# A change to a kernel

A Trainium2 kernel in Tile. Each change is traced through the code before it is run; then its result is given, and at the end why.

## The inputs

From the reference program:

~~~python
D_MODEL = 1024
BATCH = 1
SEQ = 1024
DEPTH = 1
CHUNK = 64
N_META = 16
Q_BLOCK = 128
D_CONV = 512
CONV_WIDTH = 31
N_HEADS = 8
QK_NOPE = 64
QK_ROPE = 32
V_HEAD = 64
D_ATTN = N_HEADS * V_HEAD
Q_LORA = 384
KV_LORA = 256
ROPE_THETA = 10000.0
D_MIX = D_CONV + D_ATTN
D_IN = 2 * D_CONV + Q_LORA + KV_LORA + QK_ROPE
D_FF = 2816
FFN_CONV_WIDTH = 3
EPS = 1e-6
NEG = -1e30
kernel_name = 'hymba_conformer_mla_convffn_block'
_first_inputs = setup_inputs
_narrow_inputs = setup_inputs
~~~

The reference program's inputs, by name, type and shape:

~~~text
x: float32 [1, 1024, 1024]
meta_tokens: float32 [16, 1024]
mix_norm_g: float32 [1, 1024]
w_in: float32 [1, 1024, 1696]
q_norm_g: float32 [1, 384]
w_uq: float32 [1, 384, 768]
kv_norm_g: float32 [1, 256]
w_ukv: float32 [1, 256, 1024]
conv_w: float32 [1, 31, 512]
conv_b: float32 [1, 512]
conv_ln_g: float32 [1, 512]
conv_ln_b: float32 [1, 512]
conv_out_g: float32 [1, 512]
attn_out_g: float32 [1, 512]
w_out: float32 [1, 1024, 1024]
ffn_norm_g: float32 [1, 1024]
w_ffn_up: float32 [1, 1024, 5632]
ffn_conv_w: float32 [1, 3, 5632]
ffn_conv_b: float32 [1, 5632]
w_ffn_down: float32 [1, 2816, 1024]
final_norm_g: float32 [1024]
~~~

## The kernel

This version passes the check below. Parts that the changes do not touch are left out, as marked.

~~~python
from contextlib import ExitStack
import numpy as np
import concourse.bass as bass
import concourse.tile as tile
from concourse import mybir
from concourse.masks import make_identity
from concourse._compat import with_exitstack
F32 = mybir.dt.float32
F32R = mybir.dt.float32r
I32 = mybir.dt.int32
AF = mybir.ActivationFunctionType
ALU = mybir.AluOpType
AX = mybir.AxisListType
PSUM = bass.MemoryType.PSUM
DRAM = bass.MemoryType.DRAM
P = 128
D = 1024
SEQ = 1024
NMETA = 16
T = NMETA + SEQ
TP = T + 16
Q0 = 14
NQ = T - Q0
CHUNK = 64
DC = 512
NTAP = 31
H = 8
DN = 64
DR = 32
DV = 64
QL = 384
KL = 256
FF = 2816
NFF = FF // P
EPS = 1e-6
NEG = -(2.0 ** 100)
SCALE = float((DN + DR) ** -0.5)
ROPE_THETA = 10000.0
NPAGES = 43
KT = [(0, 80)] + [(80 + 128 * i, 128) for i in range(7)] + [(976, 80)]
KG = [(0, 3), (3, 6), (6, 9)]
QT = [(16 + 128 * j, 128) for j in range(8)]
BLK = [(14, 336), (336, 720), (720, 1040)]
UNITS = [
    [(14, 336), (336, 720), (720, 1040)],
    [(80, 560), (560, 1040)],
    [(208, 620), (620, 1040)],
    [(336, 720), (720, 1040)],
    [(464, 720), (720, 1040)],
    [(592, 1040)],
    [(720, 1040)],
    [(848, 1040)],
    [(912, 1040)],
]
UCH = [(0, 342), (342, 684), (684, 1026)]
def mask_rows():
    pos = np.arange(TP)
    chunk = np.where(pos < NMETA, 0, 1 + (pos - NMETA) // CHUNK)
    real = pos < T
    qrows, krows = [], []
    for c in range(16):
        qrows.append(chunk == c)
        krows.append(chunk == c + 1)
    for qc, kc in (((3,), (4, 5)), ((9,), (10, 11)), ((14, 15), (16,))):
        qrows.append(np.isin(chunk, qc))
        krows.append(np.isin(chunk, kc))
    qm = np.where(np.array(qrows) & real, np.float32(NEG), np.float32(0)).astype(np.float32)
    km = (np.array(krows + [np.ones(TP, bool)]) & real).astype(np.float32)
    return qm, km
NMASK = 19
RM = DN + DR + NMASK
def rope_tables():
    inv_freq = (1.0 / (np.float32(ROPE_THETA) ** (np.arange(0, DR, 2, dtype=np.float32) / np.float32(DR)))).astype(np.float32)
    ang = np.arange(TP, dtype=np.float32)[:, None] * inv_freq[None, :]
    return np.cos(ang).astype(np.float32), np.sin(ang).astype(np.float32)
@with_exitstack
def block_kernel(ctx: ExitStack, tc: tile.TileContext, a: dict, out: bass.AP):
    nc = tc.nc
    V, S, G, PE, SY = nc.vector, nc.scalar, nc.gpsimd, nc.tensor, nc.sync
    cpool = ctx.enter_context(tc.tile_pool(name="consts", bufs=1))
    pages = ctx.enter_context(tc.tile_pool(name="pages", bufs=NPAGES))
    tiny = ctx.enter_context(tc.tile_pool(name="tiny", bufs=16))
    psum = ctx.enter_context(tc.tile_pool(name="psum", bufs=8, space=PSUM))
    dram = ctx.enter_context(tc.tile_pool(name="dram", bufs=1, space=DRAM))
    front = ExitStack()
    small = front.enter_context(tc.tile_pool(name="small", bufs=2))
    make = ExitStack()
    early = make.enter_context(tc.tile_pool(name="early", bufs=3))
    prob = []
    back = []
    cnt = [0]
    def nm(s):
        cnt[0] += 1
        return f"{s}_{cnt[0]}"
    def page(name, shape, dt=F32):
        return pages.tile(shape, dt, name=nm(name), tag="pg")
    def aux(name, shape, dt=F32):
        if not back:
            return page(name, shape, dt)
        return back[0].tile(shape, dt, name=nm(name), tag="aux")
    def halfpage(name, shape):
        return small.tile(shape, F32, name=nm(name), tag="half", bufs=1)
    def ea(name, tag, shape):
        return early.tile(shape, F32, name=nm(name), tag=tag)
    def pb(name, tag, shape, dt=F32):
        return prob[0].tile(shape, dt, name=nm(name), tag=tag, bufs=3 if tag == "p32" else 4)
    def ti(name, n=16):
        return tiny.tile([P, n], F32, name=nm(name), tag="ti")
    def bank(name):
        return psum.tile([P, 512], F32, name=nm(name), tag="b")
    def f(x):
        return x.bitcast(F32)
    ident = cpool.tile([P, P], F32, name="ident")
    make_identity(nc, ident)
    cosq = cpool.tile([P, 9, 16], F32, name="cosq")
    mixT = cpool.tile([P, 8], F32, name="mixT")
    sinq = cpool.tile([P, 9, 16], F32, name="sinq")
    krall = early.tile([P, 9, 2, 16], F32, name="krall", bufs=1)
    G.memset(krall, 0.0)
    latT = cpool.tile([P, 5], F32, name="latT")
    outT = cpool.tile([P, 8], F32, name="outT")
    convw = cpool.tile([P, 4, NTAP + 1], F32, name="convw")
    convc = cpool.tile([P, 4, 15], F32, name="convc")
    ffnw = cpool.tile([P, 2 * NFF, 4], F32, name="ffnw")
    def transpose(dst, src, n):
        PE.transpose(out=dst, in_=src, identity=ident[:n, :n])
    def mm3(ps, terms, first=True, last=True):
        n = len(terms)
        for i, (wh, wl, xh, xl) in enumerate(terms):
            PE.matmul(ps, lhsT=wh, rhs=xh, start=(first and i == 0), stop=False)
            PE.matmul(ps, lhsT=wh, rhs=xl, start=False, stop=False)
            PE.matmul(ps, lhsT=wl, rhs=xh, start=False, stop=(last and i == n - 1))
    def split_ps(hi, lo, ps):
        S.activation(hi, ps, AF.Copy)
        V.tensor_tensor(lo, ps, f(hi), ALU.subtract)
    epst = cpool.tile([P, 1], F32, name="epst")
    G.memset(epst, EPS)
    def rsqrt(r, ss, scale, w, n=P, eps=EPS, root=False, eng=V):
        v, t = ti("v", w)[:n], ti("t", w)[:n]
        if root:
            S.activation(t, ss, AF.Sqrt, scale=scale, bias=epst[:n])
            V.reciprocal(r, t)
        else:
            i = ti("i", w)[:n]
            V.tensor_scalar(v, ss, scale, eps, ALU.mult, ALU.add)
            V.tensor_scalar(i.bitcast(I32), v.bitcast(I32), 1, None, ALU.logical_shift_right)
            V.tensor_scalar(r.bitcast(I32), i.bitcast(I32), -1, 0x5F3759DF, ALU.mult, ALU.add)
        eng.tensor_scalar(v, ss, -0.5 * scale, -0.5 * eps, ALU.mult, ALU.add)
        for _ in range(1 if root else 3):
            if w == 1:
                V.scalar_tensor_tensor(t, r, r, v, ALU.mult, ALU.mult)
            else:
                eng.tensor_tensor(t, r, r, ALU.mult)
                eng.tensor_tensor(t, t, v, ALU.mult)
            if eng is V:
                V.scalar_tensor_tensor(r, t, 1.5, r, ALU.add, ALU.mult)
            else:
                eng.tensor_scalar(t, t, 1.5, None, ALU.add)
                eng.tensor_tensor(r, t, r, ALU.mult)
    w_in_k = a["w_in"].rearrange("(k p) c -> p k c", p=P)
    queue, ready = [], {}
    def want(key, src, shape):
        queue.append((key, src, shape))
    for m in range(4):
        want(("g", m), a["w_ag"][4 + m], [P, 8, P])
        want(("a", m), a["w_ag"][m], [P, 8, P])
    for k0 in (0, 3, 6):
        kk = min(3, 8 - k0)
        want(("kv", k0), w_in_k[:, k0:k0 + kk, 2 * DC + QL:], [P, kk, KL + DR])
    for k0 in (0, 2, 4, 6):
        want(("cq", k0), w_in_k[:, k0:k0 + 2, 2 * DC:2 * DC + QL], [P, 2, QL])
        want("uqr", a["w_uqr"].rearrange("(k p) c -> p k c", p=P), [P, 3, 256])
    uqn = a["w_uqn"].rearrange("(k p) c -> p k c", p=P)
    want(("uqn", 0), uqn[:, :, :256], [P, 3, 256])
    want("uk", a["w_uk"].rearrange("(k p) c -> p k c", p=P), [P, 2, 512])
    want(("uqn", 1), uqn[:, :, 256:], [P, 3, 256])
    want("uv", a["w_uv"].rearrange("(k p) c -> p k c", p=P), [P, 2, 512])
    for k in range(8):
        want(("out", k), a["w_out"][k * P:(k + 1) * P], [P, D])
    for i in range(NFF):
        want(("up", i), a["w_up"][i], [P, 8, P])
        want(("up", NFF + i), a["w_up"][NFF + i], [P, 8, P])
    for half in range(2):
        for k in range(NFF):
            want(("down", half, k), a["w_down"][k * P:(k + 1) * P], [P, D])
    at = {key: i for i, (key, _, _) in enumerate(queue)}
    loaded, issued, raws = [0], [0], {}
    def load(upto):
        while loaded[0] < min(upto, len(queue)):
            key, src, shape = queue[loaded[0]]
            loaded[0] += 1
            raws[key] = aux("raw", shape)
            SY.dma_start(out=raws[key], in_=src)
    def fetch(upto, eng=None):
        while issued[0] < min(upto, len(queue)):
            key, src, shape = queue[issued[0]]
            issued[0] += 1
            load(issued[0])
            raw = raws.pop(key)
            new = aux if key == ("up", 2 * NFF - 1) else page
            wh, wl = new("wh", shape, F32R), new("wl", shape, F32R)
            if key[0] == "out":
                V.tensor_scalar(raw, raw, outT[:, key[1]:key[1] + 1], None, ALU.mult)
            if eng is None:
                S.activation(wh, raw, AF.Copy)
            else:
                eng.tensor_copy(wh, raw)
            G.tensor_tensor(wl, raw, f(wh), ALU.subtract)
            ready[key] = (wh, wl)
    def weight(key, ahead=3):
        fetch(at[key] + 1 + ahead)
        return ready[key]
    def load_x(i):
        pos, n = KT[i]
        xt = page("xt", [P, D])
        if i == 0:
            SY.dma_start(out=xt[:NMETA], in_=a["meta_tokens"])
            SY.dma_start(out=xt[NMETA:80], in_=a["x"][0:64])
        elif i == 8:
            G.memset(xt[64:80], 0.0)
            SY.dma_start(out=xt[:64], in_=a["x"][960:1024])
        else:
            SY.dma_start(out=xt, in_=a["x"][pos - NMETA:pos - NMETA + n])
        return xt
    ACH = [(0, 336), (336, 720), (720, 1040)]
    accs = []
    def glu(m, c, u, ahead=3):
        gh, gl = weight(("g", m), ahead)
        ah, al = weight(("a", m), ahead)
        c0, c1 = ACH[c]
        w = c1 - c0
        pg_ = bank("pg")
        mm3(pg_[:, :w], [(gh[:, k], gl[:, k], nH[k][:, c0:c1], nL[k][:, c0:c1]) for k in range(8)])
        sg = ea("sg", "sg", [P, w])
        S.activation(sg, pg_[:, :w], AF.Sigmoid)
        pa = bank("pa")
        mm3(pa[:, :w], [(ah[:, k], al[:, k], nH[k][:, c0:c1], nL[k][:, c0:c1]) for k in range(8)])
        return V.tensor_tensor(u[:, 16 + c0:16 + c1], pa[:, :w], sg, ALU.mult).ins
    def glu_page():
        u = page("u", [P, TP])
        G.memset(u[:, :16], 0.0)
        return u
    def conv31(m, u):
        acc = page("acc", [P, NQ])
        accs.append(acc)
        n = NQ // 2
        even, odd = u[:, 0:TP:2], u[:, 1:TP:2]
        y0, y1 = acc[:, 0:NQ:2], acc[:, 1:NQ:2]
        d = halfpage("d", [P, TP // 2 - 1])
        V.tensor_scalar(y1, odd[:, 15:15 + n], convw[:, m, 30:31], convw[:, m, 31:32], ALU.mult, ALU.add)
        for k in range(15):
            V.scalar_tensor_tensor(y1, odd[:, k:k + n], convc[:, m, k:k + 1], y1, ALU.mult, ALU.add)
        V.tensor_tensor(d, even[:, 1:], odd[:, :TP // 2 - 1], ALU.subtract)
        V.tensor_tensor(even, even, odd, ALU.subtract)
        for k in range(16):
            V.scalar_tensor_tensor(y0, even[:, k:k + n], convw[:, m, 2 * k:2 * k + 1], y0 if k else y1, ALU.mult, ALU.add)
        for k in range(15):
            V.scalar_tensor_tensor(y1, d[:, k:k + n], convw[:, m, 2 * k + 1:2 * k + 2], y1, ALU.mult, ALU.add)
    nH, nL = [], []
    us = []
# ... lines 261 to 263 left out
    SY.dma_start(out=mixT, in_=a["mix_norm_gT"])
# ... lines 265 to 268 left out
    def stats_x(g):
        ss, xns = ti("ss", 3), []
        stats[g] = ss, xns
        if g == 2:
            G.memset(ss, 1.0)
        for j, i in enumerate(range(*KG[g])):
            n = KT[i][1]
            xn = page("xn", [P, D])
            xns.append(xn)
            S.activation(xn[:n], x_tiles[i][:n], AF.Square, accum_out=ss[:n, j:j + 1])
            yield
    stats = {}
    def norm_x(g):
        ss, xns = stats[g]
        r = ti("r", 3)
        rsqrt(r, ss, 1.0 / D, 3, root=(g == 1))
        for j, i in enumerate(range(*KG[g])):
            n = KT[i][1]
            V.tensor_scalar(xns[j][:n], x_tiles[i][:n], r[:n, j:j + 1], None, ALU.mult)
        return xns
    def norm_each(g):
        xns = []
        for i in range(*KG[g]):
            n = KT[i][1]
            xn, ss, r = page("xn", [P, D]), ti("ss", 1), ti("r", 1)
            S.activation(xn[:n], x_tiles[i][:n], AF.Square, accum_out=ss[:n])
            rsqrt(r[:n], ss[:n], 1.0 / D, 1, n, root=True)
            V.tensor_scalar(xn[:n], x_tiles[i][:n], r[:n], None, ALU.mult)
            xns.append(xn)
        return xns
# ... lines 299 to 321 left out
        for _ in stats_x(1):
# ... lines 323 to 326 left out
        for _ in range(2):
# ... lines 328 to 335 left out
    SY.dma_start(out=convw, in_=a["conv_wb"])
    SY.dma_start(out=cosq, in_=a["cos"].rearrange("(i p) c -> p i c", p=P))
    SY.dma_start(out=sinq, in_=a["sin"].rearrange("(i p) c -> p i c", p=P))
    SY.dma_start(out=latT, in_=a["lat_gT"])
    SY.dma_start(out=outT, in_=a["out_gT"])
    SY.dma_start(out=ffnw, in_=a["ffn_conv_wb"])
# ... lines 342 to 352 left out
    def glu3(c):
        if c == 0:
            us.append(glu_page())
        glu(3, c, us[-1])
        if c == 2:
            conv31(3, us[-1])
    def rope(dst, ps, i, n, g):
        ta = ea("ropea", "ta", [P, g, 2, 16])
        tb = ea("ropeb", "tb", [P, g, 2, 16])
        cb = cosq[:n, i, :].unsqueeze(1).unsqueeze(1).broadcast_to([n, g, 2, 16])
        sb = sinq[:n, i, :].unsqueeze(1).broadcast_to([n, g, 16])
        V.tensor_tensor(ta[:n], ps, cb, ALU.mult)
        V.tensor_tensor(tb[:n, :, 0, :], ps[:, :, 1, :], sb, ALU.mult)
        V.tensor_tensor(tb[:n, :, 1, :], ps[:, :, 0, :], sb, ALU.mult)
        G.tensor_tensor(dst[:, :, 0, :], ta[:n, :, 0, :], tb[:n, :, 0, :], ALU.subtract)
        G.tensor_tensor(dst[:, :, 1, :], ta[:n, :, 1, :], tb[:n, :, 1, :], ALU.add)
    class Latent:
        def __init__(self, name, width, step, extra):
            self.name, self.width, self.step, self.extra = name, width, step, extra
            self.tot = width + extra
            self.cH, self.cL = [], []
            self.work = {}
# ... lines 375 to 441 left out
    def rot_multiply(g, odd):
        rts = []
        wrh, wrl = weight("uqr", 4)
        for i in range(*KG[g]):
            pos, n = KT[i]
            ps = bank("pr")
            mm3(ps[:n, :256], [(cqH[k][:, pos:pos + n], cqL[k][:, pos:pos + n], wrh[:, k], wrl[:, k]) for k in range(3)])
            rt = ea("rt", "odd" if odd else "even", [P, 256])
            rope(rt[:n].rearrange("p (g x c) -> p g x c", g=H, x=2), ps[:n, :256].rearrange("p (g x c) -> p g x c", g=H, x=2), i, n, H)
            rts.append(rt)
        return rts
# ... lines 453 to 466 left out
    def rot(g, odd):
        rts[g] = rot_multiply(g, odd)
# ... lines 469 to 476 left out
    for i, step in enumerate(steps):
# ... lines 478 to 480 left out
    qmask_d = dram.tile([NMASK, TP], F32, name="qmask_d")
    kmask_d = dram.tile([NMASK + 1, TP], F32, name="kmask_d")
    SY.dma_start(out=qmask_d, in_=a["qmask"])
    SY.dma_start(out=kmask_d, in_=a["kmask"])
    qh_d = dram.tile([H, DN + DR, T], F32, name="qh_d")
    ql_d = dram.tile([H, DN + DR, T], F32, name="ql_d")
    kh_d = dram.tile([H, DN, TP], F32, name="kh_d")
    kl_d = dram.tile([H, DN, TP], F32, name="kl_d")
    krh_d = dram.tile([DR, TP], F32, name="krh_d")
    krl_d = dram.tile([DR, TP], F32, name="krl_d")
    SY.dma_start(out=krh_d, in_=f(kvH[2]))
    SY.dma_start(out=krl_d, in_=f(kvL[2]))
    mix_a_pages, mix_b_pages = {}, {}
    def mix_page(pages_, t, name):
        j = t // 2
        if j not in pages_:
            pages_[j] = page(name, [P, 2, DC] if t < 8 else [2, 1, DC])
        return pages_[j]
    def mixa(t):
        return mix_page(mix_a_pages, t, "mixa")[:P if t < 8 else 2, t % 2]
    def mixb(t):
        return mix_page(mix_b_pages, t, "mixb")[:P if t < 8 else 2, t % 2]
    first = []
# ... lines 504 to 517 left out
        SY.dma_start(out=f(kh)[DN:DN + DR], in_=krh_d)
        SY.dma_start(out=f(qh)[DN + DR:RM, Q0:T], in_=qmask_d[:, Q0:T])
        SY.dma_start(out=f(kh)[DN + DR:RM + 1], in_=kmask_d)
# ... lines 521 to 527 left out
        SY.dma_start(out=f(kl)[DN:], in_=krl_d)
        return qh, ql, kh, kl
    def spill_rotary():
        for h in range(2, H):
            q, r0 = h // 4, slice((h % 4) * DR, (h % 4 + 1) * DR)
            SY.dma_start(out=qh_d[h, DN:, Q0:T], in_=f(rqH[q])[r0, Q0:T])
            SY.dma_start(out=ql_d[h, DN:, Q0:T], in_=f(rqL[q])[r0, Q0:T])
    anchor = [None]
    def max_pass(tiles):
# ... lines 537 to 555 left out
        pt = bank("mt")
        PE.transpose(out=pt[:9, :P], in_=m, identity=ident)
        mr = small.tile([9, P], F32R, name=nm("mr"), tag="mr")
        S.activation(mr, pt[:9, :P], AF.Copy, scale=-1.0)
        SY.dma_start(out=f(qh)[RM:RM + 1, 16:T], in_=f(mr)[:8])
        shifts.append(SY.dma_start(out=f(qh)[RM:RM + 1, Q0:16], in_=f(mr)[8:9, :2]).ins)
    stream = [(h, i, c0, c1) for h in range(H) for i in range(9) for c0, c1 in UNITS[i]]
    LAST = (2, 5, 8)
    accb, oTs, probs = {}, {}, {}
    def score(u):
        h, i, c0, c1 = u
# ... lines 567 to 569 left out
        R = DN + DR
        ps = bank("st")
# ... lines 572 to 586 left out
    PLV = [4, 4, 4, 3, 3, 2, 2, 2]
    def weigh(u):
        h, i, c0, c1 = u
# ... lines 590 to 593 left out
        for b, (lo, hi) in enumerate(BLK):
# ... lines 595 to 604 left out
            if i == LAST[b]:
                if b == 0:
                    oTs[h] = page("oT", [DV + 1, TP])
                S.activation(oTs[h][:, lo:hi], accb[h, b][:DV + 1, :hi - lo], AF.Copy)
    def collect(h):
        oT = oTs.pop(h)
        for t0, t1 in ((0, 4), (4, 8), (8, 9)):
            pt = bank("ot")
            pv = pt.rearrange("p (t d) -> p t d", d=P)
            for t in range(t0, t1):
                q, n = (16 + 128 * t, P) if t < 8 else (Q0, 2)
                transpose(pv[:n, t - t0, :DV + 1], oT[:, q:q + n], DV + 1)
            n = P if t0 < 8 else 2
            rc = ti("rc", 4)
            V.reciprocal(rc[:n, :t1 - t0], pv[:n, :t1 - t0, DV])
            for t in range(t0, t1, 2):
                m = min(2, t1 - t)
                dst = mix_page(mix_b_pages, t, "mixb")[:n, :m, h * DV:(h + 1) * DV]
                V.tensor_tensor(dst, pv[:n, t - t0:t - t0 + m, :DV], rc[:n, t - t0:t - t0 + m].unsqueeze(2).broadcast_to([n, m, DV]), ALU.mult)
    def pair(pr):
        for kind in ((1, 0) if pr == 0 else (0, 1)):
            if kind == 0:
                wh, wl = weight(("uqn", pr // 2), 1)
                o = (pr % 2) * P
                terms = [(wh[:, k, o:o + P], wl[:, k, o:o + P], cqH[k], cqL[k]) for k in range(3)]
                chunks = [(14, 356), (356, 698), (698, 1040)]
            else:
                wh, wl = weight("uk", 1)
                o = pr * P
                terms = [(wh[:, k, o:o + P], wl[:, k, o:o + P], kvH[k], kvL[k]) for k in range(2)]
                chunks = [(0, 352), (352, 704), (704, 1056)]
            sh, sl = page("sh", [P, TP], F32R), page("sl", [P, TP], F32R)
            for c0, c1 in chunks:
                ps = bank("pq")
                mm3(ps[:, :c1 - c0], [(w0, w1, xh[:, c0:c1], xl[:, c0:c1]) for w0, w1, xh, xl in terms])
                split_ps(sh[:, c0:c1], sl[:, c0:c1], ps[:, :c1 - c0])
                yield
            if pr == 0:
                first.insert(0, (sh, sl))
            elif pr == 3:
                late.append((kind, sh, sl))
            else:
                spill(pr, kind, sh, sl)
    late, shifts = [], []
    def spill(pr, kind, sh, sl):
        for j in range(2):
            h, rows = 2 * pr + j, slice(j * DN, (j + 1) * DN)
            if kind == 0:
                SY.dma_start(out=qh_d[h, :DN, Q0:T], in_=f(sh)[rows, Q0:T])
                SY.dma_start(out=ql_d[h, :DN, Q0:T], in_=f(sl)[rows, Q0:T])
            else:
                SY.dma_start(out=kh_d[h], in_=f(sh)[rows])
                SY.dma_start(out=kl_d[h], in_=f(sl)[rows])
    order = [8, 0, 1, 2, 3, 4, 5, 6, 7]
    def conv_branch():
        lng = page("lng", [P, D])
        SY.dma_start(out=lng[:, :DC], in_=a["conv_ln_g"].partition_broadcast(P))
        SY.dma_start(out=lng[:, DC:], in_=a["conv_ln_b"].partition_broadcast(P))
        mv, rv = ti("mv", 18), ti("rv", 9)
        mvv = mv.rearrange("p (t c) -> p t c", c=2)
        G.memset(mv, 1.0)
        for t in order:
            q, n = (2 + 128 * t, P) if t < 8 else (0, 2)
            y = mixa(t)
            pt = bank("ut")
            for c in range(4):
                transpose(pt[:n, c * P:(c + 1) * P], accs[c][:, q:q + n], P)
            st = ti("st", 6)
            V.bn_stats(st[:n], pt[:n])
            V.bn_aggr(mvv[:n, t], st[:n])
            V.scalar_tensor_tensor(y, pt[:n], mvv[:n, t, 0:1], lng[:n, :DC], ALU.subtract, ALU.mult)
            yield
        rsqrt(rv, mvv[:, :, 1], 1.0, 9)
        yield
        for t in order:
            n = P if t < 8 else 2
            y = mixa(t)
            V.scalar_tensor_tensor(y, y, rv[:n, t:t + 1], lng[:n, DC:], ALU.mult, ALU.add)
            th = page("th", [P, DC])
            S.activation(th[:n], y, AF.Tanh, scale=0.5)
            V.scalar_tensor_tensor(y, th[:n], 1.0, y, ALU.add, ALU.mult)
            yield
    h_d = dram.tile([SEQ, D], F32, name="h_d")
    KP = [(0, 3), (3, 6), (6, 8)]
    n2H, n2L = [None] * 3, [None] * 3
    def mix_part(t, g, mH, mL):
        n = P if t < 8 else 2
        y = (mixb if g else mixa)(t)
        pt = bank("mt")
        pv = pt.rearrange("p (k c) -> p k c", c=P)
        for k in range(4):
            transpose(pv[:, k, :n], y[:, k * P:(k + 1) * P], n)
        ks = slice(4 * g, 4 * g + 4)
        if t == 8:
            split_ps(mH[:, ks, :n], mH[:, ks, LOW:LOW + n], pv[:, :, :n])
        else:
            split_ps(mH[:, ks], mL[:, ks], pv)
    mixes = {}
    LOW = 32
    ra, rb = ti("ra", 9), ti("rb", 9)
    def branch_norm(r, mix, eps):
        ss = ti("ss", 9)
        G.memset(ss, 1.0)
        for t in order:
            n = P if t < 8 else 2
            j = halfpage("junk", [P, DC])
            S.activation(j[:n], mix(t), AF.Square, accum_out=ss[:n, t:t + 1])
        rsqrt(r, ss, 1.0 / DC, 9, eps=eps)
    def mix_a(t):
        mH = page("mH", [P, 8, P], F32R)
        if t == 8:
            G.memset(f(mH), 0.0)
            mL = None
        else:
            mL = page("mL", [P, 8, P], F32R)
        mixes[t] = (mH, mL)
        mix_part(t, 0, mH, mL)
    def mix_b(t):
        mix_part(t, 1, *mixes[t])
    def up_row(m):
        return aux("row", [P, NQ])
    def up_mm(m, row, c):
        held = 18 + (m if m < NFF else m - NFF + 1) + 2 * (m < 2 * NFF - 1)
        wh, wl = weight(("up", m), max(m == NFF - 1, min(3, (NPAGES - held) // 2)))
        c0, c1 = UCH[c]
        ps = bank("up")
        mm3(ps[:, :342], [(wh[:, k], wl[:, k], n2H[c][k // 3][:, k % 3], n2L[c][k // 3][:, k % 3]) for k in range(8)])
        S.activation(row[:, c0:c1], ps[:, :342], AF.Copy)
    def up_all(m):
        row = up_row(m)
        for c in range(3):
            up_mm(m, row, c)
        return row
    def project(t, g):
        mH, mL = mixes[t]
        pss = [bank("po") for _ in range(2)]
        for hf in range(2):
            cs = slice(hf * 512, hf * 512 + 512)
            ws = [weight(("out", k), 0) for k in range(4 * g, 4 * g + 4)]
            if t < 8:
                mm3(pss[hf], [(mH[:, 4 * g + k], mL[:, 4 * g + k], wh[:, cs], wl[:, cs]) for k, (wh, wl) in enumerate(ws)])
            else:
                for k, w in enumerate(ws):
                    for j in range(2):
                        PE.matmul(pss[hf], lhsT=mH[:, 4 * g + k], rhs=w[j][:, cs], start=(k + j == 0), stop=(k == 3 and j == 1))
        return pss
    def residual(t):
        q, n = (2 + 128 * t, P) if t < 8 else (0, 2)
        ht = aux("ht", [P, D])
        if t < 8:
            SY.dma_start(out=ht, in_=a["x"][t * P:(t + 1) * P])
        else:
            SY.dma_start(out=ht[:2], in_=a["meta_tokens"][14:16])
        return t, q, n, ht
    def add_branch(t, q, n, ht, pss, r):
        for hf in range(2):
            cs = slice(hf * 512, hf * 512 + 512)
            V.scalar_tensor_tensor(ht[:n, cs], pss[hf][:n], r[:n, t:t + 1], ht[:n, cs], ALU.mult, ALU.add)
            if t == 8:
                lo = page("lo", [n, 512])
                S.activation(lo, pss[hf][LOW:LOW + n], AF.Copy)
                V.scalar_tensor_tensor(ht[:n, cs], lo, r[:n, t:t + 1], ht[:n, cs], ALU.mult, ALU.add)
    def ffn_norm(t, q, n, ht):
        if t < 8:
            SY.dma_start(out=h_d[t * P:(t + 1) * P], in_=ht)
        n2 = aux("n2", [P, D])
        ss, r = ti("ss", 1), ti("r", 1)
        S.activation(n2[:n], ht[:n], AF.Square, accum_out=ss[:n])
        rsqrt(r[:n], ss[:n], 1.0 / D, 1, n)
        V.scalar_tensor_tensor(n2[:n], ht[:n], r[:n], ffng[:n], ALU.mult, ALU.mult)
        return q, n, n2
    def spread(q, n, n2):
        for g, (k0, k1) in enumerate(KP):
            pt = bank("nt")
            pv = pt.rearrange("p (k c) -> p k c", c=P)
            for k in range(k0, k1):
                transpose(pv[:, k - k0, :n], n2[:n, k * P:(k + 1) * P], n)
            for c, (c0, c1) in enumerate(UCH):
                b0, b1 = max(c0, q), min(c1, q + n)
                if b0 >= b1:
                    continue
                if n2H[c] is None:
                    n2H[c], n2L[c] = [None] * 3, [None] * 3
                if n2H[c][g] is None:
                    n2H[c][g] = page("n2H", [P, k1 - k0, 342], F32R)
                    n2L[c][g] = page("n2L", [P, k1 - k0, 342], F32R)
                split_ps(n2H[c][g][:, :, b0 - c0:b1 - c0], n2L[c][g][:, :, b0 - c0:b1 - c0], pv[:, :k1 - k0, b0 - q:b1 - q])
    slots = {}
    for j, _ in enumerate(pair(0)):
        if j == 4:
            rot_transpose(2, rts[2])
    slots[0], slots[1] = load_head(0), load_head(1)
    spill_rotary()
    for _ in pair(1):
        pass
    fill = max_pass(slots[0])
    for pr in (2, 3):
        for j, _ in enumerate(pair(pr)):
            next(fill, None)
            if pr == 3 and j % 2 == 0:
                next(fill, None)
    wvh, wvl = weight("uv", 0)
    vH, vL = [], []
    for i in range(9):
        if i == 3:
            next(fill, None)
        pos, n = KT[i]
        j = i % 2
# ... lines 813 to 821 left out
        G.memset(f(l_)[:, j, :, DV:], 0.0)
        ps = bank("pv")
        mm3(ps[:n], [(kvH[k][:, pos:pos + n], kvL[k][:, pos:pos + n], wvh[:, k], wvl[:, k]) for k in range(2)])
        pv = ps[:n].rearrange("p (h d) -> p h d", h=H)
        split_ps(h_[:n, j, :, :DV], l_[:n, j, :, :DV], pv)
    for _ in fill:
        pass
    make.close()
    prob.append(front.enter_context(tc.tile_pool(name="prob", bufs=4)))
    LAG = 4
    side = conv_branch()
    SIDE = [10 + 3 * i for i in range(10)] + [40 + 4 * i for i in range(10)]
    fill = iter(())
    for g in range(len(stream) + LAG):
        if g < len(stream):
            u = stream[g]
            h = u[0]
            if g == 0 or stream[g - 1][0] != h:
                if g == 0:
                    with tc.issue_after(shifts[0]):
                        for kind, sh, sl in late:
                            spill(3, kind, sh, sl)
                        slots[2] = load_head(2)
                elif h + 2 < H:
                    slots[h + 2] = load_head(h + 2)
                fill = max_pass(slots[h + 1]) if h + 1 < H else iter(())
                if h >= 5:
                    fetch(at[("out", 0)] + (2, 5, 8)[h - 5], V)
            score(u)
            next(fill, None)
            next(fill, None)
            if g in SIDE:
                with tc.issue_after(anchor[0]):
                    next(side, None)
        if g >= LAG:
            u = stream[g - LAG]
            weigh(u)
            if g - LAG + 1 == len(stream):
                for _ in side:
                    pass
                front_half = []
                for t in (8, 0):
                    mix_a(t)
                    front_half.append((residual(t), project(t, 0)))
                branch_norm(ra, mixa, 4 * EPS)
            if g - LAG + 1 == len(stream) or stream[g - LAG + 1][0] != u[0]:
                slots.pop(u[0])
                collect(u[0])
    branch_norm(rb, mixb, EPS)
    front.close()
    back.append(ctx.enter_context(tc.tile_pool(name="aux", bufs=6)))
    ffng = page("ffng", [P, D])
    SY.dma_start(out=ffng, in_=a["ffn_norm_g"].partition_broadcast(P))
    mix_b(8)
    mix_b(0)
    prev = []
    for j, t in enumerate(order):
        if j == 7:
            fetch(at["up", 0] + 2)
        if j + 2 < 9:
            mix_a(order[j + 2])
            mix_b(order[j + 2])
        cur, pss = front_half.pop(0) if j < 2 else (residual(t), project(t, 0))
        add_branch(*cur, pss, ra)
        pss = project(t, 1)
        mixes.pop(t)
        add_branch(*cur, pss, rb)
        prev.append(cur)
        if len(prev) > 2:
            spread(*ffn_norm(*prev.pop(0)))
    while len(prev) > 1:
        spread(*ffn_norm(*prev.pop(0)))
    last = ffn_norm(*prev[0])
    rows = {0: up_row(0), NFF: up_row(NFF)}
    for m, c in ((0, 0), (0, 1), (NFF, 0)):
        up_mm(m, rows[m], c)
    spread(*last)
    for m, c in ((0, 2), (NFF, 1), (NFF, 2)):
        up_mm(m, rows[m], c)
    def conv3(m, row):
        tg = page("tg", [P, SEQ]) if m < NFF else aux("tv", [P, SEQ])
        V.tensor_scalar(tg, row[:, 2:2 + SEQ], ffnw[:, m, 2:3], ffnw[:, m, 3:4], ALU.mult, ALU.add)
        V.scalar_tensor_tensor(tg, row[:, 1:1 + SEQ], ffnw[:, m, 1:2], tg, ALU.mult, ALU.add)
        V.scalar_tensor_tensor(tg, row[:, 0:SEQ], ffnw[:, m, 0:1], tg, ALU.mult, ALU.add)
        return tg
    gated = []
    for i in range(NFF):
        tg = conv3(i, rows.get(i) or up_all(i))
        S.activation(tg, tg, AF.Silu)
        tv = conv3(NFF + i, rows.get(NFF + i) or up_all(NFF + i))
        V.tensor_tensor(tg, tg, tv, ALU.mult)
        gated.append(tg)
    fg = page("fg", [P, D])
    SY.dma_start(out=fg, in_=a["final_norm_g"].partition_broadcast(P))
    gps = {}
    def gate_split(half, k):
        gp = page("gp", [P, 2, 512], F32R)
        src = gated[k][:, half * 512:half * 512 + 512]
        S.activation(gp[:, 0], src, AF.Copy)
        V.tensor_tensor(gp[:, 1], src, f(gp)[:, 0], ALU.subtract)
        gps[half, k] = gp
    dsteps = [(half, k) for half in range(2) for k in range(NFF)]
    for s in dsteps[:2]:
        gate_split(*s)
    def down(ps, half, t, c0, c1, k0, k1, first, last):
        ts_ = slice(t * P, (t + 1) * P)
        terms = []
        for k in range(k0, k1):
            (wh, wl), gp = ready["down", half, k], gps[half, k]
            terms.append((gp[:, 0, ts_], gp[:, 1, ts_], wh[:, c0:c1], wl[:, c0:c1]))
        mm3(ps[:, :c1 - c0], terms, first, last)
    ENDK = 4
    for half in range(2):
        accd = [bank("pd") for _ in range(8)]
        hts = []
        for k in range(NFF):
            weight(("down", half, k), 2)
            s = half * NFF + k
            if s + 2 < len(dsteps):
                gate_split(*dsteps[s + 2])
            if k < NFF - ENDK:
                for t in range(4):
                    for hf in range(2):
                        ends = half == 1 and t == 3 and hf == 1 and k == NFF - ENDK - 1
                        down(accd[2 * t + hf], half, t, hf * 512, hf * 512 + 512, k, k + 1, k == 0, ends)
            if k >= NFF - 8 and k % 2 == 0:
                r0 = (half * 4 + len(hts)) * P
                ht = page("hr", [P, D])
                SY.dma_start(out=ht, in_=h_d[r0:r0 + P])
                hts.append(ht)
        for t in range(4):
            r0 = (half * 4 + t) * P
            ht, o = hts[t], page("o", [P, D])
            ss, r = ti("ss", 4), ti("r", 1)
            last = half == 1 and t == 3
            cuts = [(0, 512), (512, 768), (768, D)] if last else [(0, 512), (512, D)]
            if last:
                V.tensor_tensor(ht[:, 512:], accd[7], ht[:, 512:], ALU.add)
            for j, (c0, c1) in enumerate(cuts):
                own = last and j > 0
                ps = bank("pd") if own else accd[2 * t + j]
                down(ps, half, t, c0, c1, NFF - ENDK, NFF, own, True)
                V.tensor_tensor(ht[:, c0:c1], ps[:, :c1 - c0], ht[:, c0:c1], ALU.add)
                S.activation(o[:, c0:c1], ht[:, c0:c1], AF.Square, accum_out=ss[:, j:j + 1])
            for j in range(1, len(cuts)):
                V.tensor_tensor(ss[:, :1], ss[:, :1], ss[:, j:j + 1], ALU.add)
            rsqrt(r, ss[:, :1], 1.0 / D, 1, root=True)
            for c0 in (0, 512):
                cs = slice(c0, c0 + 512)
                V.scalar_tensor_tensor(o[:, cs], ht[:, cs], r, fg[:, cs], ALU.mult, ALU.mult)
                SY.dma_start(out=out[r0:r0 + P, cs], in_=o[:, cs])
def lay_out(i):
    c = np.ascontiguousarray
    g = {k: np.asarray(v) for k, v in i.items()}
    w_in = g["w_in"][0]
    r = {
        "x": c(g["x"][0]), "meta_tokens": c(g["meta_tokens"]), "w_in": c(w_in),
        "w_ag": c(w_in[:, :2 * DC].reshape(8, P, 8, P).transpose(2, 1, 0, 3)),
        "w_out": c(g["w_out"][0]), "w_down": c(g["w_ffn_down"][0]),
        "w_up": c(g["w_ffn_up"][0].reshape(8, P, 2 * NFF, P).transpose(2, 1, 0, 3)),
    }
    for n in ("conv_ln_g", "conv_ln_b", "ffn_norm_g"):
# ... lines 984 to 996 left out
    fw = np.concatenate([g["ffn_conv_w"][0], g["ffn_conv_b"]], axis=0)
    r["ffn_conv_wb"] = c(fw.reshape(4, 2 * NFF, P).transpose(2, 1, 0))
    cos, sin = rope_tables()
    ct, st = np.zeros((9, P, 16), np.float32), np.zeros((9, P, 16), np.float32)
# ... lines 1001 to 1005 left out
def kernel(**inputs):
    import concourse.bacc as bacc
    from concourse.bass_utils import run_bass_kernel_spmd
    arrays = lay_out(inputs)
    nc = bacc.Bacc("TRN2", target_bir_lowering=False, num_devices=1)
    aps = {k: nc.dram_tensor(k, v.shape, mybir.dt.from_np(v.dtype), kind="ExternalInput").ap() for k, v in arrays.items()}
    out = nc.dram_tensor("out", (SEQ, D), F32, kind="ExternalOutput").ap()
    with tile.TileContext(nc, schedule_with_timeline_sim=True) as tc:
        block_kernel(tc, aps, out)
    r = run_bass_kernel_spmd(nc, [arrays], core_ids=[0])
    return r.results[0]["out"].reshape(1, SEQ, D)
~~~

## The check

Each version is built for the chip and then run in the instruction-level simulator with its race detector on. The run must end, and the outputs must be finite and agree with the reference within bounds. A version can fail by a data race, a semaphore race, a deadlock, NaN or inf, wrong values, a read of memory that it has not written, or a refusal by the build. The simulator fills memory that was never written with NaN and refuses most reads of bytes that still belong to an earlier tile. Tile gives a tile its slot at its first write; tiles of one tag take their slots in the order in which the code first writes them, while other ready work may be reordered; a deadlock over slots is found when the kernel is built. The race detector takes semaphore waits and drains, with what follows from them, as order. Queue order serves between TensorE's matmuls and transposes, except in the row-tile case below; on another engine it does not order a compute instruction's write after an earlier compute instruction's read, whatever the distance. It also counts as data races, when nothing orders them, two engines on one PSUM bank and 32-partition quadrant, reads included; two matmuls from different row tiles of one tiling mode into one bank and quadrant; and two Pool instructions in which different Q7 cores both read or both write the same 16 partitions, the cores being counted from each operand's start partition. A wait on an engine's compute instruction covers its earlier compute instructions. Most reads of SBUF or PSUM bytes last written under another tensor's name are refused, padding included.

## Change 1, to the kernel above

~~~diff
--- before.py
+++ after.py
@@ -52,7 +52,8 @@
     [(848, 1040)],
     [(912, 1040)],
 ]
-UCH = [(0, 342), (342, 684), (684, 1026)]
+SCH = [(0, 258), (258, 514)]
+HALF = 514
 def mask_rows():
     pos = np.arange(TP)
     chunk = np.where(pos < NMETA, 0, 1 + (pos - NMETA) // CHUNK)
@@ -177,9 +178,6 @@
     want("uv", a["w_uv"].rearrange("(k p) c -> p k c", p=P), [P, 2, 512])
     for k in range(8):
         want(("out", k), a["w_out"][k * P:(k + 1) * P], [P, D])
-    for i in range(NFF):
-        want(("up", i), a["w_up"][i], [P, 8, P])
-        want(("up", NFF + i), a["w_up"][NFF + i], [P, 8, P])
     for half in range(2):
         for k in range(NFF):
             want(("down", half, k), a["w_down"][k * P:(k + 1) * P], [P, D])
@@ -197,8 +195,7 @@
             issued[0] += 1
             load(issued[0])
             raw = raws.pop(key)
-            new = aux if key == ("up", 2 * NFF - 1) else page
-            wh, wl = new("wh", shape, F32R), new("wl", shape, F32R)
+            wh, wl = page("wh", shape, F32R), page("wl", shape, F32R)
             if key[0] == "out":
                 V.tensor_scalar(raw, raw, outT[:, key[1]:key[1] + 1], None, ALU.mult)
             if eng is None:
@@ -685,20 +682,20 @@
             V.scalar_tensor_tensor(y, th[:n], 1.0, y, ALU.add, ALU.mult)
             yield
     h_d = dram.tile([SEQ, D], F32, name="h_d")
-    KP = [(0, 3), (3, 6), (6, 8)]
-    n2H, n2L = [None] * 3, [None] * 3
-    def mix_part(t, g, mH, mL):
+    def mix_part(t, g):
         n = P if t < 8 else 2
         y = (mixb if g else mixa)(t)
+        m = page("mx", [P, 2, 4, P], F32R)
+        mixes[t, g] = m
         pt = bank("mt")
         pv = pt.rearrange("p (k c) -> p k c", c=P)
         for k in range(4):
             transpose(pv[:, k, :n], y[:, k * P:(k + 1) * P], n)
-        ks = slice(4 * g, 4 * g + 4)
         if t == 8:
-            split_ps(mH[:, ks, :n], mH[:, ks, LOW:LOW + n], pv[:, :, :n])
+            G.memset(f(m)[:, 0], 0.0)
+            split_ps(m[:, 0, :, :n], m[:, 0, :, LOW:LOW + n], pv[:, :, :n])
         else:
-            split_ps(mH[:, ks], mL[:, ks], pv)
+            split_ps(m[:, 0], m[:, 1], pv)
     mixes = {}
     LOW = 32
     ra, rb = ti("ra", 9), ti("rb", 9)
@@ -710,43 +707,110 @@
             j = halfpage("junk", [P, DC])
             S.activation(j[:n], mix(t), AF.Square, accum_out=ss[:n, t:t + 1])
         rsqrt(r, ss, 1.0 / DC, 9, eps=eps)
-    def mix_a(t):
-        mH = page("mH", [P, 8, P], F32R)
-        if t == 8:
-            G.memset(f(mH), 0.0)
-            mL = None
-        else:
-            mL = page("mL", [P, 8, P], F32R)
-        mixes[t] = (mH, mL)
-        mix_part(t, 0, mH, mL)
-    def mix_b(t):
-        mix_part(t, 1, *mixes[t])
-    def up_row(m):
-        return aux("row", [P, NQ])
-    def up_mm(m, row, c):
-        held = 18 + (m if m < NFF else m - NFF + 1) + 2 * (m < 2 * NFF - 1)
-        wh, wl = weight(("up", m), max(m == NFF - 1, min(3, (NPAGES - held) // 2)))
-        c0, c1 = UCH[c]
-        ps = bank("up")
-        mm3(ps[:, :342], [(wh[:, k], wl[:, k], n2H[c][k // 3][:, k % 3], n2L[c][k // 3][:, k % 3]) for k in range(8)])
-        S.activation(row[:, c0:c1], ps[:, :342], AF.Copy)
-    def up_all(m):
-        row = up_row(m)
-        for c in range(3):
-            up_mm(m, row, c)
-        return row
+    xs, bf = {}, {}
+    zero = cpool.tile([P, 4, 2], F32, name="zero")
+    G.memset(zero, 0.0)
+    def operand(c, name):
+        if (c, name) not in xs:
+            w = SCH[c][1] - SCH[c][0]
+            xs[c, name] = page("x" + name + "h", [P, 4, w], F32R), page("x" + name + "l", [P, 4, w], F32R)
+        return xs[c, name]
+    def put(c, name, cols, src):
+        h, l = operand(c, name)
+        split_ps(h[:, :, cols], l[:, :, cols], src)
+    def spread_first(c, o, n, pvs):
+        cols = slice(o, o + n)
+        if c not in bf:
+            w = SCH[c][1] - SCH[c][0]
+            bf[c] = [page("bf", [P, 4, w]) for _ in range(2)]
+        for g, name in enumerate(("B11", "B21")):
+            put(c, name, cols, pvs[g])
+            S.activation(bf[c][g][:, :, cols], pvs[g], AF.Copy)
+    def spread_second(c, o, n, b12, b22):
+        cols = slice(o, o + n)
+        b11, b21 = (b[:, :, cols] for b in bf[c])
+        ta, tb = page("ta", [P, 2, 4, P]), page("tb", [P, 2, 4, P])
+        t1, t2, t3, t4 = (x[:, j, :, :n] for x in (ta, tb) for j in range(2))
+        V.tensor_tensor(t1, b12, b11, ALU.subtract)
+        V.tensor_tensor(t2, b22, t1, ALU.subtract)
+        put(c, "B22", cols, b22)
+        G.tensor_tensor(t3, t2, b11, ALU.subtract)
+        G.tensor_tensor(t4, b21, t2, ALU.subtract)
+        for name, x in (("T1", t1), ("T2", t2), ("T3", t3), ("T4", t4)):
+            put(c, name, cols, x)
+    def load_up(m):
+        raw = aux("raw", [P, 8, P])
+        SY.dma_start(out=raw, in_=a["w_up"][m])
+        return raw
+    def up_weights(i, raws_):
+        ra_, rb_ = raws_
+        a11, a12, a21, a22 = ra_[:, 0:4], ra_[:, 4:8], rb_[:, 0:4], rb_[:, 4:8]
+        sa, sb = page("sa", [P, 2, 4, P]), page("sb", [P, 2, 4, P])
+        s1, s2, s3, s4 = sa[:, 0], sa[:, 1], sb[:, 0], sb[:, 1]
+        W = {}
+        def make(name, src):
+            W[name] = page("uw", [P, 2, 4, P], F32R)
+            split_ps(W[name][:, 0], W[name][:, 1], src)
+        make("A11", a11)
+        yield W
+        V.tensor_tensor(s3, a11, a21, ALU.subtract)
+        make("S3", s3)
+        yield W
+        V.tensor_tensor(s1, a21, a22, ALU.add)
+        make("S1", s1)
+        yield W
+        V.tensor_tensor(s2, s1, a11, ALU.subtract)
+        make("S2", s2)
+        yield W
+        make("A12", a12)
+        yield W
+        make("A22", a22)
+        yield W
+        V.tensor_tensor(s4, a12, s2, ALU.subtract)
+        make("S4", s4)
+        yield W
+    def up_pair(W, rows, c, step):
+        w = SCH[c][1] - SCH[c][0]
+        o1 = SCH[c][0]
+        skip = 2 if c == 0 else 0
+        o2 = HALF + (0 if c == 0 else 256)
+        first, second = slice(o1, o1 + w), slice(o2, o2 + 256)
+        b1, b2, b3, b4 = (bank("up") for _ in range(4))
+        tmp = page("tmp", [P, 3, 258])
+        p1, u2, u3 = (tmp[:, j, :w] for j in range(3))
+        def product(ps, wn, xn, fresh):
+            (xh, xl), wt = xs[c, xn], W[wn]
+            for k in range(4):
+                for wj, x in ((0, xh), (0, xl), (1, xh)):
+                    PE.matmul(ps[:, :w], lhsT=wt[:, wj, k], rhs=x[:, k], start=(fresh and k == 0 and wj == 0 and x is xh),
+                              stop=(k == 3 and wj == 1), skip_group_check=True)
+            step()
+        product(b1, "A11", "B11", True)
+        S.activation(p1, b1[:, :w], AF.Copy)
+        product(b3, "S3", "T3", True)
+        product(b4, "S1", "T1", True)
+        product(b1, "S2", "T2", False)
+        S.activation(u2, b1[:, :w], AF.Copy)
+        V.tensor_tensor(u3, b3[:, :w], u2, ALU.add)
+        V.tensor_tensor(rows[1][:, second], b4[:, skip:w], u3[:, skip:], ALU.add)
+        product(b2, "A12", "B21", True)
+        V.tensor_tensor(rows[0][:, first], b2[:, :w], p1, ALU.add)
+        product(b3, "A22", "T4", False)
+        V.tensor_tensor(rows[1][:, first], b3[:, :w], u2, ALU.add)
+        product(b4, "S4", "B22", False)
+        V.tensor_tensor(rows[0][:, second], b4[:, skip:w], u2[:, skip:], ALU.add)
     def project(t, g):
-        mH, mL = mixes[t]
+        m = mixes.pop((t, g))
         pss = [bank("po") for _ in range(2)]
         for hf in range(2):
             cs = slice(hf * 512, hf * 512 + 512)
             ws = [weight(("out", k), 0) for k in range(4 * g, 4 * g + 4)]
             if t < 8:
-                mm3(pss[hf], [(mH[:, 4 * g + k], mL[:, 4 * g + k], wh[:, cs], wl[:, cs]) for k, (wh, wl) in enumerate(ws)])
+                mm3(pss[hf], [(m[:, 0, k], m[:, 1, k], wh[:, cs], wl[:, cs]) for k, (wh, wl) in enumerate(ws)])
             else:
                 for k, w in enumerate(ws):
                     for j in range(2):
-                        PE.matmul(pss[hf], lhsT=mH[:, 4 * g + k], rhs=w[j][:, cs], start=(k + j == 0), stop=(k == 3 and j == 1))
+                        PE.matmul(pss[hf], lhsT=m[:, 0, k], rhs=w[j][:, cs], start=(k + j == 0), stop=(k == 3 and j == 1))
         return pss
     def residual(t):
         q, n = (2 + 128 * t, P) if t < 8 else (0, 2)
@@ -772,23 +836,22 @@
         S.activation(n2[:n], ht[:n], AF.Square, accum_out=ss[:n])
         rsqrt(r[:n], ss[:n], 1.0 / D, 1, n)
         V.scalar_tensor_tensor(n2[:n], ht[:n], r[:n], ffng[:n], ALU.mult, ALU.mult)
-        return q, n, n2
-    def spread(q, n, n2):
-        for g, (k0, k1) in enumerate(KP):
-            pt = bank("nt")
-            pv = pt.rearrange("p (k c) -> p k c", c=P)
-            for k in range(k0, k1):
-                transpose(pv[:, k - k0, :n], n2[:n, k * P:(k + 1) * P], n)
-            for c, (c0, c1) in enumerate(UCH):
-                b0, b1 = max(c0, q), min(c1, q + n)
-                if b0 >= b1:
-                    continue
-                if n2H[c] is None:
-                    n2H[c], n2L[c] = [None] * 3, [None] * 3
-                if n2H[c][g] is None:
-                    n2H[c][g] = page("n2H", [P, k1 - k0, 342], F32R)
-                    n2L[c][g] = page("n2L", [P, k1 - k0, 342], F32R)
-                split_ps(n2H[c][g][:, :, b0 - c0:b1 - c0], n2L[c][g][:, :, b0 - c0:b1 - c0], pv[:, :k1 - k0, b0 - q:b1 - q])
+        return t, q, n, n2
+    def spread(t, q, n, n2):
+        pvs = []
+        for g in range(2):
+            pv = bank("nt").rearrange("p (k c) -> p k c", c=P)
+            for k in range(4):
+                transpose(pv[:, k, :n], n2[:n, (4 * g + k) * P:(4 * g + k + 1) * P], n)
+            pvs.append(pv[:, :, :n])
+        if t == 8:
+            spread_first(0, 0, n, pvs)
+        elif t < 4:
+            spread_first(t // 2, (2, 130, 0, 128)[t], n, pvs)
+        else:
+            spread_second((t - 4) // 2, (2, 130, 0, 128)[t - 4], n, *pvs)
+            if t == 4:
+                spread_second(0, 0, 2, zero, zero)
     slots = {}
     for j, _ in enumerate(pair(0)):
         if j == 4:
@@ -861,7 +924,7 @@
                     pass
                 front_half = []
                 for t in (8, 0):
-                    mix_a(t)
+                    mix_part(t, 0)
                     front_half.append((residual(t), project(t, 0)))
                 branch_norm(ra, mixa, 4 * EPS)
             if g - LAG + 1 == len(stream) or stream[g - LAG + 1][0] != u[0]:
@@ -869,54 +932,74 @@
                 collect(u[0])
     branch_norm(rb, mixb, EPS)
     front.close()
-    back.append(ctx.enter_context(tc.tile_pool(name="aux", bufs=6)))
+    back.append(ctx.enter_context(tc.tile_pool(name="aux", bufs=8)))
     ffng = page("ffng", [P, D])
     SY.dma_start(out=ffng, in_=a["ffn_norm_g"].partition_broadcast(P))
-    mix_b(8)
-    mix_b(0)
-    prev = []
+    mix_part(8, 1)
+    mix_part(0, 1)
+    prev, firsts = [], {}
+    def first_branch(t):
+        cur, pss = front_half.pop(0) if front_half else (residual(t), project(t, 0))
+        add_branch(*cur, pss, ra)
+        firsts[t] = cur
+    raws_up = {}
+    done_a = 0
     for j, t in enumerate(order):
-        if j == 7:
-            fetch(at["up", 0] + 2)
+        while done_a < min(9, j + 4):
+            if done_a > 1:
+                mix_part(order[done_a], 0)
+            first_branch(order[done_a])
+            done_a += 1
         if j + 2 < 9:
-            mix_a(order[j + 2])
-            mix_b(order[j + 2])
-        cur, pss = front_half.pop(0) if j < 2 else (residual(t), project(t, 0))
-        add_branch(*cur, pss, ra)
-        pss = project(t, 1)
-        mixes.pop(t)
-        add_branch(*cur, pss, rb)
+            mix_part(order[j + 2], 1)
+        cur = firsts.pop(t)
+        add_branch(*cur, project(t, 1), rb)
         prev.append(cur)
         if len(prev) > 2:
             spread(*ffn_norm(*prev.pop(0)))
-    while len(prev) > 1:
+    raws_up[0] = load_up(0), load_up(NFF)
+    while prev:
         spread(*ffn_norm(*prev.pop(0)))
-    last = ffn_norm(*prev[0])
-    rows = {0: up_row(0), NFF: up_row(NFF)}
-    for m, c in ((0, 0), (0, 1), (NFF, 0)):
-        up_mm(m, rows[m], c)
-    spread(*last)
-    for m, c in ((0, 2), (NFF, 1), (NFF, 2)):
-        up_mm(m, rows[m], c)
     def conv3(m, row):
-        tg = page("tg", [P, SEQ]) if m < NFF else aux("tv", [P, SEQ])
-        V.tensor_scalar(tg, row[:, 2:2 + SEQ], ffnw[:, m, 2:3], ffnw[:, m, 3:4], ALU.mult, ALU.add)
+        tg = page("tg", [P, SEQ])
+        S.activation(tg, row[:, 2:2 + SEQ], AF.Identity, scale=ffnw[:, m, 2:3], bias=ffnw[:, m, 3:4])
         V.scalar_tensor_tensor(tg, row[:, 1:1 + SEQ], ffnw[:, m, 1:2], tg, ALU.mult, ALU.add)
         V.scalar_tensor_tensor(tg, row[:, 0:SEQ], ffnw[:, m, 0:1], tg, ALU.mult, ALU.add)
         return tg
-    gated = []
+    gated_d = dram.tile([NFF, P, SEQ], F32, name="gated_d")
+    def start_pair(i):
+        if i < NFF and i not in raws_up:
+            raws_up[i] = load_up(i), load_up(NFF + i)
+        return up_weights(i, raws_up.pop(i)) if i < NFF else iter(())
+    W = None
+    for W in start_pair(0):
+        pass
     for i in range(NFF):
-        tg = conv3(i, rows.get(i) or up_all(i))
+        ahead = start_pair(i + 1)
+        rows = [page("row", [P, NQ]) for _ in range(2)]
+        up_pair(W, rows, 0, lambda: None)
+        nxt = []
+        def step():
+            for w_ in ahead:
+                nxt.append(w_)
+                break
+        up_pair(W, rows, 1, step)
+        for w_ in ahead:
+            nxt.append(w_)
+        if nxt:
+            W = nxt[-1]
+        tg = conv3(i, rows[0])
         S.activation(tg, tg, AF.Silu)
-        tv = conv3(NFF + i, rows.get(NFF + i) or up_all(NFF + i))
+        tv = conv3(NFF + i, rows[1])
         V.tensor_tensor(tg, tg, tv, ALU.mult)
-        gated.append(tg)
+        SY.dma_start(out=gated_d[i], in_=tg)
     fg = page("fg", [P, D])
     SY.dma_start(out=fg, in_=a["final_norm_g"].partition_broadcast(P))
     gps = {}
     def gate_split(half, k):
         gp = page("gp", [P, 2, 512], F32R)
-        src = gated[k][:, half * 512:half * 512 + 512]
+        src = page("gt", [P, 512])
+        SY.dma_start(out=src, in_=gated_d[k][:, half * 512:half * 512 + 512])
         S.activation(gp[:, 0], src, AF.Copy)
         V.tensor_tensor(gp[:, 1], src, f(gp)[:, 0], ALU.subtract)
         gps[half, k] = gp
~~~

### Trace

1. Hunks in order.
- `UCH` gives way to `SCH = [(0, 258), (258, 514)]` and `HALF = 514`.
- The `up` entries leave the `want` queue, and `fetch` always uses `page`.
- `mix_part` allocates one `mx` page per (t, g). `mix_a`, `mix_b` and `up_mm` go.
- New: `zero` in `cpool`, `operand`, `put`, `spread_first`, `spread_second`, `load_up`, `up_weights` and `up_pair` (four PSUM banks).
- `spread` writes 7 operands per column chunk.
- The `aux` pool goes from `bufs=6` to `bufs=8`.
- The order loop runs first branches ahead. `conv3` starts on ScalarE, and its `tv` moves to `page`.
- `gated_d` goes to DRAM, and `gate_split` reloads from it.

2. Is the seven-product algebra right?
- The code has s1 = a21+a22, s2 = s1−a11, s3 = a11−a21, s4 = a12−s2. It has t1 = b12−b11, t2 = b22−t1, t3 = t2−b11 = b22−b12, t4 = b21−t2.
- b1 holds A11·B11, copied to p1. It then gains S2·T2, which gives u2. u3 = S3T3+u2.
- rows[1] second = S1T1+u3, which is C22. rows[0] first = A12B21+p1, which is C11.
- rows[1] first = S3T3+A22·t4+u2. With t4 negated against the usual T4, the plus sign is right for C21.
- rows[0] second = S1T1+S4B22+u2, which is C12. The algebra holds.

3. Do the columns cover 0 to 1026?
- t=8 puts columns 0–1 at offset 0 of chunk 0. t=0 and t=1 go to offsets 2 and 130, reaching 258. t=2 and t=3 go to offsets 0 and 128 of chunk 1, reaching 514.
- t=4 starts at q=514, at offset 2 of chunk 0. t=7 ends at 128+128 of chunk 1.
- Offsets 0–1 of the second half come from `spread_second(0, 0, 2, zero, zero)`, whose `bf` columns t=8 wrote.
- `skip = 2` drops them on output, so `second` is 514–770 and then 770–1026. Every column of `rows` is written before `conv3` reads it.

4. Are the PSUM accumulations sound?
- `product(b1, "S2", "T2", False)` adds without `start` after a ScalarE read of b1. The Trainium skill says a synchronised read of a partial sum inside a group is allowed. It also says engine accesses do not alter the written bits.
- b3 and b4 follow the same pattern, and each bank belongs to one tile whose first matmul had `start`. No other `start` falls in it. Tile orders the read against the next matmul on the same bank.
- In `spread_first`, `S.activation(bf[c][g]..., pvs[g], AF.Copy)` shares a bank with the VectorE subtract of `put`. Tile serialises two engines on one bank within a tensor.

5. Are the operands legal?
- GpSimd computes t3 and t4 from t2, `bf` slices and b21, all in SBUF.
- Each VectorE instruction has at most one PSUM input: `b12` with b11, `b22` with t1, and `b3` with u2.
- `mix_part(8, g)` clears `f(m)[:, 0]` before the two split writes, and `project` reads only `m[:, 0, k]` for t=8. The unwritten `m[:, 1]` stays unread.

6. Do page slots run out in code order?
- Operands take 7 names × 2 tiles × 2 chunks = 28 pages.
- In the up phase 7 weight pages are live, plus sa and sb (2), tmp (1) and rows (2). That makes 40 of 43.
- `step()` runs after each product of chunk 1. The next `A11` is therefore made after the old `A11` has its last reader, and so on in the same name order: A11, S3, S1, S2, A12, A22, S4.
- After the rows come two `tg` pages, when sa, sb and tmp are done: 28+7+2+2 = 39.
- At j=7 of the order loop: 12 first-half pages and bf, 10 new ones, up to 4 of ta/tb, 8 second-group out weights, ffng and one mx make 36. The first four out weights end with `first_branch(7)` at j=5. No cycle over `pg` appears.

7. Does `aux` have enough slots?
- The ht tiles of t=8 and t=0 are pages, since `back` was still empty.
- At j=4, ht of t=1..6 are live, and n2 of t=1 makes seven. At j=5, t=2..7 plus one n2 make seven. Eight slots suffice.

8. The larger pool needs a space sum, in bytes per partition.
- Pages: the largest tile is [P, TP] = 1056×4 = 4224, and 43 of them make 181632.
- Tiny: the largest printed is `mv` with 18 floats, 72 padded to 96, and 16 of them make 1536.
- Consts: ident 512, cosq 576, mixT 32, sinq 576, latT 32, outT 32, convw 512, convc 256, ffnw 704, epst 32 and zero 32 sum to 3296.
- Together these come to 186464, all open to the end of the kernel.
- `aux`: raw, ht and n2 are 4096 each, and eight make 32768. The total is 219232.

9. What is the limit?
- The Trainium skill's SBUF page gives 224 KiB per partition, less 16 KiB of DMA-descriptor scratch, or about 208 KiB (about 212992). The total stands 6240 above it.
- Test against the passing version: aux was 6 × 4128 (a row of 1026 floats is 4104, padded), or 24768. Without `zero`, 186432 + 24768 = 211200, which is 1792 under the limit. A seventh slot would not have fitted, which agrees with that limit.

10. Could something release room?
- `make.close()` and `front.close()` run before `aux` opens, and their space is already left out of the sum. `pages`, `tiny` and `cpool` belong to `ctx` and stay open.
- `NPAGES = 43` is unchanged. Pages of [P, TP] still exist (`glu_page`, `sh`), so the slot size cannot shrink. Left-out lines could only add to these pools. The overflow stands.

11. Remaining places.
- `for w_ in ahead: ... break` leaves the generator usable, because `ahead` still references it.
- `gated_d[i]` is written before `gate_split` reads it, under the same DRAM tile, so Tile orders the two.
- `AF.Identity` takes [P, 1] scale and bias pointers, which ScalarE accepts.

12. Weighing. The algebra, columns, PSUM groups and slot order all close. The one fault is the eight-slot `aux` pool beside 43 pages, about 6 KB over the usable SBUF. It does not depend on any schedule and is met before simulation. The forecast is that the build refuses the kernel for lack of SBUF space. The residual doubt is whether the builder's real limit is the 208 KiB figure.

Verdict before the run: the build refuses it (chance of passing: 14 in 100).

### Result

The version was refused by the build.

~~~text
ValueError: Not enough space for pool "aux" with 32 kb per partition, max_allocated=0 in MemoryType.SB. There was 25.25 kb per partition left
  Pool allocated at kernel.py:935
  line 1097, in kernel: block_kernel(tc, aps, out)
~~~

## Trying a fix

Steps 8 and 9 found it: `bufs=8` makes `aux` 32 kb, and 25.25 kb is left. Six slots of 4096 bytes take 24 kb, but step 7's seven live tiles exceed six. Moving `n2` to `page` leaves at most six `ht` and keeps the look-ahead.

~~~diff
--- before.py
+++ after.py
@@ -832,5 +832,5 @@
         if t < 8:
             SY.dma_start(out=h_d[t * P:(t + 1) * P], in_=ht)
-        n2 = aux("n2", [P, D])
+        n2 = page("n2", [P, D])
         ss, r = ti("ss", 1), ti("r", 1)
         S.activation(n2[:n], ht[:n], AF.Square, accum_out=ss[:n])
@@ -933,5 +933,5 @@
     branch_norm(rb, mixb, EPS)
     front.close()
-    back.append(ctx.enter_context(tc.tile_pool(name="aux", bufs=8)))
+    back.append(ctx.enter_context(tc.tile_pool(name="aux", bufs=6)))
     ffng = page("ffng", [P, D])
     SY.dma_start(out=ffng, in_=a["ffn_norm_g"].partition_broadcast(P))
~~~

Six slots need 24 kb of the 25.25 kb. At j=4 `ht` of t=1 to 6 fill them; t=7 takes the slot freed by `ffn_norm` of t=1. Pages peak near 38 of 43 at `spread` of t=6: 28 operands, 4 `bf`, 4 of `ta` and `tb`, `ffng` and `n2`. The up phase stays at 40. What remains is a fault the refusal hid, such as accuracy or an unforeseen slot cycle. Chance of passing: 77 in 100.

The patched version passed the check.

The run confirms that the patched version builds and agrees with the reference in the simulator; it was not run on a chip. The patch cures the refusal and keeps the look-ahead. It gives up two `aux` slots and lets `n2` draw on `pages`. The two hunks ran only together, so the need for the `n2` hunk rests on counting live tiles. The page counts were not printed by the run.

## Why change 1 failed

The rule is the pool allocator's: slots times the largest tile of the tag, summed over the pool's tags, must fit in what the open pools leave when the pool opens. The message gives both sides, 32 kb and 25.25 kb. `pages`, `tiny` and `cpool` stay open on `ctx`. The kernel before the change was protected by its `bufs=6`: its largest `aux` tile, `row`, has 1026 floats, and six slots padded to 4128 make 24768 bytes.

On a chip. The build refuses this version, so no program exists and nothing reaches a chip.

The trace in hindsight. Steps 8 to 10 decided it, by the right cause.

Step 9, "The total stands 6240 above it": 25.25 kb is 25856 bytes, so the excess is 32768 − 25856 = 6912.

Step 9, "1792 under the limit": with the message's remainder and 32 bytes for `zero`, the earlier kernel had 25888 − 24768 = 1120 to spare.

Both inherit step 8's 186464, as does step 12's "about 6 KB over"; against 208 KiB the message implies 187136, so 672 bytes are missing. Where they lie is not shown; left-out lines, which step 10 allowed for, may hold them. The doubt over the builder's limit is settled only so far: 25.25 kb remained. The slot counts of step 7 recount correctly. The refused build did not reach the algebra and PSUM steps; the patched version, which leaves those lines alone, passed.

To carry over. When a change raises the `bufs` or the largest tile of a pool, multiply its slots by the largest tile of each tag, add every pool open at the same time, and compare the sum with the space that a partition offers. Then count live tiles per trip to see whether moving one tile to a pool with spare slots, or a shorter lookahead, would need fewer slots.
